# A change to a kernel

A Trainium2 kernel in raw Bass. Each change is traced through the code before it is run; then its result is given, and at the end why.

## The inputs

From the reference program:

~~~python
D_MODEL = 1024
BATCH = 1
SEQ = 256
DEPTH = 2
N_MIXERS = 2
N_RET_LAYERS = (DEPTH + 1) // 2
N_MLA_LAYERS = DEPTH // 2
ROPE_BASE = 10000.0
NORM_EPS = 1e-6
RET_HEADS = 4
RET_QK_DIM = D_MODEL // RET_HEADS
RET_V_DIM = 2 * RET_QK_DIM
RET_WIDTH = RET_HEADS * RET_V_DIM
RET_CHUNK = 128
MLA_HEADS = 16
MLA_NOPE = 128
MLA_ROPE = 64
MLA_V = 128
Q_LORA = 3 * D_MODEL // 4
KV_LORA = D_MODEL // 4
MLA_WIDTH = MLA_HEADS * MLA_V
Q_BLOCK = 128
PLE_DIM = 256
DEPTH_2 = 1
CONV_CH = D_MODEL // 2
CONV_K = 31
CONV_GROUPS = 8
POOL_CH = D_MODEL // 2
POOL_WINDOWS = (2, 4, 8, 16)
N_POOL_GROUPS = len(POOL_WINDOWS)
POOL_GROUP_CH = POOL_CH // N_POOL_GROUPS
POOL_GROUP_OUT = D_MODEL // N_POOL_GROUPS
N_BRANCH = 2
COL_A_VAL = CONV_CH
COL_A_GATE = 2 * CONV_CH
COL_POOL = 2 * CONV_CH + POOL_CH
COL_GATE_A = COL_POOL + D_MODEL
IN_COLS = COL_POOL + N_BRANCH * D_MODEL
D_FF = ((8 * D_MODEL // 3 + 127) // 128) * 128
FFN_K = 3
ALPHA = (2.0 * DEPTH_2) ** 0.25
LN_EPS = 1e-5
def setup_inputs(seed=0):
    out = dict(first_inputs(seed))
    for name, value in second_inputs(seed + 1).items():
        if name != "x":
            out[name + "_2"] = value
    return out
def setup_inputs(seed=0):
    import zlib
    import numpy as np
    out = dict(_drawn_inputs(seed))
    spreads = {}
    factors = {'post_norm_g': 2.781,
     'ret_gn_g': 3.234,
     'mla_q_norm_g': 5.723,
     'mla_kv_norm_g': 3.746,
     'b_ada_2': 8.0,
     'w_dw_a_2': 3.903,
     'b_dw_a_2': 8.0,
     'ln_a_g_2': 35.102,
     'ln_a_b_2': 64.0,
     'w_pw_a_2': 3.651,
     'pool_scale_2': 64.0,
     'ln1_b_2': 2.856,
     'b_dw_f_2': 27.409,
     'ln2_b_2': 2.832}
    for name, (base, spread) in spreads.items():
        noise = np.random.default_rng([zlib.crc32(name.encode()), seed]).standard_normal(out[name].shape)
        drawn = base * np.exp(spread * noise) if base else spread * noise
        out[name] = __import__('jax').numpy.asarray(drawn.astype(out[name].dtype))
    for name, factor in factors.items():
        out[name] = (out[name] * factor).astype(out[name].dtype)
    return out
~~~

## The kernel

This version passes the check below. Parts that the changes do not touch are left out, as marked.

~~~python
from contextlib import ExitStack
import numpy as np
import concourse.bass as bass
from concourse import mybir
F32 = mybir.dt.float32
F32R = mybir.dt.float32r
I32 = mybir.dt.int32
ALU = mybir.AluOpType
AX_X = mybir.AxisListType.X
ACT = mybir.ActivationFunctionType
P = 128
T = 256
D = 1024
DT = D // P
RING = 4
SLOT_PAD, ROW_AT, STRIP_HI, STRIP_LO = 64, 0, 16, 48
# ... lines 17 to 21 left out
WINDOWS = (2, 4, 8, 16)
FF_TILES = 22
SCALE = (MLA_NOPE + MLA_ROPE) ** -0.5
ALPHA = 2.0 ** 0.25
# ... lines 26 to 28 left out
COLS = {}
# ... lines 30 to 41 left out
B_MIN = B_PG0 + 8
B_MG = B_MIN + 9
# ... lines 44 to 51 left out
B_PW = B_POOL + 1
B_WO = B_PW + 4
B_UP = B_WO + 8
B_DN = B_UP + 2 * FF_TILES
# ... lines 56 to 85 left out
def program(nc, x_in, pre_in, p_in, pos_in, cols_in, rows_in, mask_in, tri_in, cnt_in, ident_in, ada_in, c_row, g_rows, w, out):
    ctx = ExitStack()
    with ctx:
        def sb(name, shape, dt=F32):
            return ctx.enter_context(nc.sbuf_tensor(name, shape, dt))
        def sem(name):
            return ctx.enter_context(nc.semaphore(name))
# ... lines 93 to 98 left out
        X = sb("X", [P, 2, D])
        H = sb("H", [P, DT, 2, T], F32R)
        Y = sb("Y", [P, FF_TILES, 2, T], F32R)
        S = sb("S", [P, 4, 2, T], F32R)
# ... lines 103 to 105 left out
        Z = sb("Z", [P, DT, T])
        G = sb("G", [P, 16, T])
        praw = sb("praw", [P, 2, T])
        WK = sb("WK", [P, 20, T])
        TAB = sb("TAB", [P, 4, T])
        maskd = sb("maskd", [P, RET_HEADS, T])
        tri = sb("tri", [P, 3 * P])
        cnt = sb("cnt", [P, 4, 16])
# ... lines 114 to 127 left out
        ve = sb("ve", [P, 2, 2])
        rts = sb("rts", [P, 2, 2])
        pb = sb("pb", [P, 2])
# ... lines 131 to 137 stand in the diff
        WT = flat(Z[:]).rearrange("p (t d) -> p t d", t=2)
        ROW_A, ROW_B, ROW_C, ROW_D = (flat(G[:, 4 * n:4 * n + 4, :]) for n in range(4))
        ROW_G1, ROW_G2 = flat(maskd[:]), flat(TAB[:])
        SQ = WK[:, 8:16, :]
        Q, K = WK[:, 0:2, :], WK[:, 2:4, :]
        V = WK[:, 4:8, :].rearrange("p a t -> p (a t)").rearrange("p (t v) -> p t v", t=2)
        AT = WK[:, 16:18, :].rearrange("p a t -> p (a t)")
# ... lines 145 to 169 left out
        PB = [ctx.enter_context(nc.psum_tensor(f"bank{i}", [P, 1024], F32)) for i in range(4)]
        bank = [PB[i // 2][:, 512 * (i % 2):512 * (i % 2) + 512] for i in range(8)]
        GA, GD = bank[0:2], bank[2:4]
# ... lines 173 to 175 left out
        lo_done, hi_done, pe_done = sem("lo_done"), sem("hi_done"), sem("pe_done")
# ... lines 177 to 183 left out
        in_cols, in_pos, in_const, in_p = sem("in_cols"), sem("in_pos"), sem("in_const"), sem("in_p")
        in_x, in_x1, in_ident, in_pre = sem("in_x"), sem("in_x1"), sem("in_ident"), sem("in_pre")
        row_a, row_b, row_c, row_d = sem("row_a"), sem("row_b"), sem("row_c"), sem("row_d")
# ... lines 187 to 192 left out
        tok_done, row_sq, row_root, row_var = sem("tok_done"), sem("row_sq"), sem("row_root"), sem("row_var")
        pow_step, act_root, ssq_half = sem("pow_step"), sem("act_root"), sem("ssq_half")
        dve_step, wt_ready, turned_psum, turn_hi, turn_lo = (sem("dve_step"), sem("wt_ready"), sem("turned_psum"),
                                                              sem("turn_hi"), sem("turn_lo"))
        shifted_a, shifted_d = sem("shifted_a"), sem("shifted_d")
        ln1_done, final = sem("ln1_done"), sem("final")
# ... lines 199 to 214 left out
        conv_tap, act_conv, convh_ready, conv_ready, aff = ([sem(f"conv_tap{c}") for c in range(4)], sem("act_conv"), sem("convh_ready"),
                                                             sem("conv_ready"), sem("aff"))
        merged_t, merged_hi, merged_lo, pads = sem("merged_t"), sem("merged_hi"), sem("merged_lo"), sem("pads")
# ... lines 218 to 223 stand in the diff
            return cols[:, bass.ds(t + COLS[name], 1)] if not isinstance(t, int) else col(name, t)
        PARTNER = [p ^ 16 for p in range(32)]
        def pair(a, t):
# ... lines 227 to 229 left out
        def parts_of(b, n=1024):
            if b in KEPT:
                k = KEPT.index(b)
                a = Y[:, 4 * k:4 * k + 4, :, :].rearrange("p k c t -> p (k c t)")
                return a[:, 0:n], a[:, 1024:1024 + n]
            h, l = (ROW_AT, ROW_AT) if row_block(b) else (STRIP_HI, STRIP_LO)
            return whi[:, b % RING, h:h + n], wlo[:, b % RING, l:l + n]
# ... lines 237 to 242 left out
        def tok(t):
            return slice(P * t, P * t + P)
        def quad(b, q):
            return b[:, 512 * q:512 * q + 512].rearrange("p (k m) -> p k m", k=4)
        def over(a, n):
            return a.unsqueeze(1).to_broadcast([P, n, T])
# ... lines 249 to 258 stand in the diff
        def _(sp):
            def load(base, src, n, per=0, i=0):
                s = base % RING
                sp.wait_ge(lo_done, base + 1 + per * i)
                sp.dma_start(raw[:, s, 0:n], src).then_inc(raw_loaded[s], 16)
            def load_loop(base, name, count, per, first=0):
                blocks, n = w[name], w[name].shape[2]
                with sp.Fori(0, count) as i:
                    for j in range(per):
                        load(base + j, blocks[bass.ds(per * i + first + j, 1)].rearrange("b p n -> p (b n)"), n, per, i)
            def load_some(base, name, j0, j1):
                blocks, n = w[name], w[name].shape[2]
                for j in range(j0, j1):
                    load(base + j, blocks[j], n)
            def load_spare(b, src):
                sp.dma_start(spare_in(SPARE[b]), src).then_inc(spare_loaded[SPARE[b]], 16)
            def load_plain(base, name, j0, j1):
                for j in range(j0, j1):
                    sp.wait_ge(pe_done, base + j + 1)
                    load(base + j, w[name][j], 1024)
            def load_plain_loop(base, name, count, per):
                with sp.Fori(0, count) as i:
                    for j in range(per):
                        sp.wait_ge(pe_done, base + j + 1 + per * i)
# ... lines 283 to 285 left out
            def store_gate(n):
                sp.wait_ge(mod_done, 5 * n + 5)
                sp.dma_start(g_rows[n], mod[:, 16 + 24 * n:24 + 24 * n]).then_inc(g_stored, 16)
            def load_gate(n, dst, loaded):
                sp.wait_ge(g_stored, 16 * n + 16)
                sp.dma_start(dst, g_rows[n].rearrange("p t -> (p t)").partition_broadcast(P)).then_inc(loaded, 16)
            def load_row(dst, r, loaded):
                sp.dma_start(dst, rows_in[r].partition_broadcast(P)).then_inc(loaded, 16)
            sp.dma_start(X[:, 0, :], x_in[:, 0, :]).then_inc(in_x, 16)
            sp.dma_start(X[:, 1, :], x_in[:, 1, :]).then_inc(in_x1, 16)
            load_some(B_HEAD, "head", 0, 2)
            sp.dma_start(cols[:], cols_in).then_inc(in_cols, 16)
            sp.dma_start(posi, pos_in.partition_broadcast(P)).then_inc(in_pos, 16)
# ... lines 299 to 372 left out
        def _(pe):
            mm = nc.tensor.matmul
            def products(base, parts, per=0, i=0, before=(), done=1):
                s = base % RING
                pe.wait_ge(lo_done, base + RING + 1 + per * i)
                for n, (t, a, o, start, stop) in enumerate(parts):
                    if n < len(before) and before[n]:
                        pe.wait_ge(*before[n])
                    hi = whi[:, s, STRIP_HI + t * P:STRIP_HI + t * P + P]
                    lo = wlo[:, s, STRIP_LO + t * P:STRIP_LO + t * P + P]
                    mm(o, hi, a[:, 0, :], start=start, stop=False)
                    mm(o, hi, a[:, 1, :], start=False, stop=False)
                    last = mm(o, lo, a[:, 0, :], start=False, stop=stop)
                if done:
                    last.then_inc(pe_done, 1)
            def plain_strip(base, o, t, before=(), done=1):
                s = base % RING
                pe.wait_ge(raw_loaded[s], raw_count(base))
                for k in range(8):
# ... lines 392 to 394 left out
                    last = mm(o[:, tok(t)], raw[:, s, c], WT[:, t, c], start=(k == 0), stop=(k == 7))
                if t == 1:
                    last.then_inc(pe_done, done)
            def plain_strips(one, two, t, before):
                for base, _ in (one, two):
                    pe.wait_ge(raw_loaded[base % RING], raw_count(base))
                for k in range(8):
                    pe.wait_ge(*before[k])
                    c = slice(k * P, k * P + P)
                    last = mm(one[1][:, tok(t)], raw[:, one[0] % RING, c], WT[:, t, c], start=(k == 0), stop=(k == 7))
# ... lines 405 to 407 left out
            def plain_tokens(base, o, per=0, i=0):
                s = base % RING
                pe.wait_ge(raw_loaded[s], raw_count(base) + 16 * (per // RING) * i)
                for k in range(8):
                    c = slice(k * P, k * P + P)
                    last = mm(o.rearrange("p (t m) -> p t m", t=2), raw[:, s, c], WT[:, :, c], start=(k == 0), stop=(k == 7))
                last.then_inc(pe_done, 1)
# ... lines 415 to 426 left out
            def loaded(base):
                pe.wait_ge(lo_done, base + RING + 1)
            def row_products(base, o, t, a, k0, start, stop, ks=(0, 1)):
                hi, lo = parts_of(base)
                for k in ks:
                    c = slice(512 * k, 512 * k + 512)
                    mm(o, a[:, k0 + k, 0, tok(t)], hi[:, c], start=start and k == 0, stop=False)
                    mm(o, a[:, k0 + k, 0, tok(t)], lo[:, c], start=False, stop=False)
                    last = mm(o, a[:, k0 + k, 1, tok(t)], hi[:, c], start=False, stop=stop and k == 1)
                return last
            def half(n, t, h):
                return PB[n + t][:, 512 * h:512 * h + 512]
            def token_pass(base, t, h, a, j0, n, before=(), flip=0):
                for j in range(j0, n):
                    b = base + n * h + j
                    if t == 0:
                        loaded(b)
                    if j < len(before) and before[j]:
                        pe.wait_ge(*before[j])
                    last = row_products(b, half(2, t, h ^ flip), t, a, 2 * j, j == 0, j == n - 1)
                    if t == 1:
# ... lines 448 to 453 stand in the diff
                    loaded(b)
                    if j < len(before) and before[j]:
                        pe.wait_ge(*before[j])
                    row_products(b, half(2, 0, h ^ flip), 0, a, 2 * j, j == 0, j == n - 1)
                    row_products(b, half(2, 1, h ^ flip), 1, a, 2 * j, j == 0, j == n - 1).then_inc(pe_done, 1)
            def hold(b, n):
                for _ in range(n):
                    mm(b[:, 0:P], ones[:], ones[:], start=True, stop=True)
            def turn_tile(u, t, src, b, qs=(0, 1)):
                for q in qs:
                    pe.wait_ge(wt_ready, 2 * (u + t) + q + 1)
                    for k in range(4):
                        last = nc.tensor.transpose(b[:, 512 * q + P * k:512 * q + P * k + P],
                                                   src[:, t, 512 * q + P * k:512 * q + P * k + P], ident[:])
                    last.then_inc(turned_psum, 1)
            def tile_waits(u, t):
                return [(turn_lo, 2 * (u + t) + 1), None, (turn_lo, 2 * (u + t) + 2)]
            def conv_mean():
                pe.wait_ge(conv_sum, 2)
                mm(M2[:, 0:T], ones[:], CS[:, 0, :], start=True, stop=True).then_inc(mean_psum, 1)
            def conv_squares():
                pe.wait_ge(conv_sum, 3)
                for k in range(2):
                    last = mm(M3[:, 0:T], ones[:], SQ[:, k, :], start=(k == 0), stop=(k == 1))
                last.then_inc(stat_ready, 1)
# ... lines 479 to 526 left out
            def head_rest(n0, i):
                pe.wait_ge(groot, i + n0 + 1)
                for j in range(4):
# ... lines 530 to 532 left out
                    for k in range(2):
                        kk = 2 * j + k
                        c = slice(512 * k, 512 * k + 512)
                        for t, o in ((0, M0), (1, M1)):
# ... lines 537 to 539 left out
                            last = mm(o, Hl[:, kk, tt], whi[:, s, c], start=False, stop=(kk == 7))
# ... lines 541 to 545 left out
                for d in range(2):
                    last = mm(M2[:, T:T + P], K[:, d, P:T], Q[:, d, P:T], start=(d == 0), stop=(d == 1))
# ... lines 548 to 553 left out
                for t in range(4):
# ... lines 555 to 557 left out
                    last = mm(o[:, P:T], V[:, 1, c], AT[:, T:T + P], start=False, stop=True)
# ... lines 559 to 602 left out
            def group(o, i, gates):
# ... lines 604 to 615 left out
                for k in range(2):
                    c = slice(512 * k, 512 * k + 512)
                    for t, v in ((0, M0), (1, M1)):
# ... lines 619 to 621 left out
                        last = mm(v, Sl[:, 2 + k, tt], whi[:, s, c], start=False, stop=(k == 1))
# ... lines 623 to 626 left out
                def gate_strip(j, k0=0, k1=8):
                    if k1 - k0 < 8:
                        if k0 == 0:
                            pe.wait_ge(act_free, at(A_GRP + 5 + j, 6))
                        products(base + 8 + j, [(k, H[:, k, :, :], halves(GA[j])[0], k == 0, k == 7) for k in range(k0, k1)],
                                 done=int(k1 == 8))
# ... lines 633 to 729 left out
            for j in range(3, 8):
# ... lines 731 to 734 left out
                strip(B_WA + j, halves(b)[j % 2], H, before=h_waits(U_LNA) if j == 3 else ())
# ... lines 736 to 759 left out
            for j in range(4):
# ... lines 761 to 763 left out
                    pe.wait_ge(dve_free, V_POOL + 2 + j - 1)
                b = bank[j]
                products(B_PW + j, [(4 * n + k, Y[:, k, :, :], halves(b)[n], k == 0, k == 3)
# ... lines 767 to 773 stand in the diff
            up = [halves(free_a(A_UP + j // 2))[j % 2] for j in range(4)]
            plain_strips((B_UP, up[0]), (B_UP + 2, up[2]), 0, [(shifted_a, k + 13) for k in range(8)])
            plain_strip(B_UP + 1, up[1], 0)
            plain_strip(B_UP + 3, up[3], 0)
            turn_tile(U_LNB, 1, WT, PB[3])
            plain_strips((B_UP, up[0]), (B_UP + 2, up[2]), 1,
                         [(shifted_a, k + 21) for k in range(4)] + [(shifted_d, k + 5) for k in range(4)])
            plain_strip(B_UP + 1, up[1], 1, done=2)
            plain_strip(B_UP + 3, up[3], 1)
            strips_a(B_UP + 4, A_UP + 2, 10, U_LNB)
# ... lines 784 to 790 stand in the diff
            def split(base, n=1024, per=0, i=0):
                b = base + AHEAD
                if b >= B_END:
# ... lines 794 to 799 left out
                if b not in KEPT:
                    act.wait_ge(pe_done, used_first(b) + per * i)
                activation(parts_of(b + (per * i if isinstance(i, int) else 0), n)[0], block_in(b, n), ACT.Copy).then_inc(hi_done, 1)
            def used(base, per=0, i=0):
                act.wait_ge(pe_done, base + RING + 1 + per * i)
# ... lines 805 to 810 left out
            def table(func):
                activation(warm[:, tables[0]:tables[0] + 1], ones[:, 0:1], func)
                tables[0] += 1
            sums = [0]
            def square_sum(src, o, total):
                sums[0] += 1
                activation(o, src, ACT.Square, accum_out=total).then_inc(row_sq, 1)
            def row_root_of(t, src, size, offset):
                activation(rts[:, t, 0:1], src, ACT.Sqrt, bias=offset, scale=1.0 / size).then_inc(act_root, 1)
            def first_half(t):
                act.wait_ge(row_sq, sums[0])
                activation(pb[:, t:t + 1], ssq[:, t, 0:1], ACT.Identity, bias=eps[:, 0:1], scale=1.0 / D).then_inc(ssq_half, 1)
# ... lines 823 to 826 left out
            def var_root(n, t):
                act.wait_ge(row_var, n)
# ... lines 829 to 835 left out
            def shift_part(u, t, q, b, gain, offset):
                zt = WT[:, t, :].rearrange("p (k m) -> p k m", k=8)
                act.wait_ge(turned_psum, 2 * (u + t) + q + 1)
                for k in range(4 * q, 4 * q + 4):
                    activation(zt[:, k, :], b[:, P * k:P * k + P], ACT.Identity, bias=mod[:, offset + k:offset + k + 1],
                               scale=mod[:, gain + k:gain + k + 1]).then_inc(shifted_a, 1)
# ... lines 842 to 849 left out
            def out_rows(base, k, ada0, n, flip=0):
                def square_half(t, h):
                    c0 = 512 * (h ^ flip)
# ... lines 853 to 915 left out
            def p_hi(layer):
                act.wait_ge(in_p, 16 * layer + 16)
                activation(Sh[:, 0:2, :], praw[:], ACT.Copy).then_inc(ph_ready, 1)
# ... lines 919 to 945 left out
            activation(siluc[:], col("c", 0, 8), ACT.Silu).then_inc(silu_c, 1)
            table(ACT.Sin)
# ... lines 948 to 956 stand in the diff
            activation(TAB[:, 0:2, :], rt, ACT.Sin).then_inc(trig_ready, 1)
            act.wait_ge(c_stored, 16)
            act.dma_start(crow[:], c_row.rearrange("p t -> (p t)").partition_broadcast(P)).then_inc(c_loaded, 16)
            act.wait_ge(lo_done, RING + B_HEAD + 5)
            def head(i, more):
                load_ada(0, 4, i)
                load_ada(1, 4, i)
                for j in range(3, 12):
# ... lines 965 to 976 left out
                    if j == 11:
                        act.wait_ge(gstat, i + 1)
                        activation(root[:], GA[0][:, 0:T], ACT.Sqrt, bias=col("rms_eps"), scale=1.0 / RET_V).then_inc(groot, 1)
                evac(B_HEAD + 11, 1, SG[:, 2:4, :], ACT.Silu, 12, i)
# ... lines 981 to 983 left out
                activation(dyn(Yh, 4 * i, 4), YF, ACT.Copy).then_inc(yh_ready, 1)
                if more:
# ... lines 986 to 991 stand in the diff
            p_hi(0)
            out_rows(B_RO, K_RO, 16, 0, 1)
# ... lines 994 to 1002 left out
            table(ACT.Sigmoid)
            act.wait_ge(tok_done, K_PG0 + 1)
            sigmoid(0, 0, 0, X_PLE0)
            square_x(0, 0, X_PLE0 + 1)
            act.wait_ge(tok_done, K_PG0 + 2)
# ... lines 1008 to 1026 left out
            def qkv_hi(t):
                hi_quad(U_QKV, t, 0, PB[2 + t], ((0, 2), (2, 2)),
                        {0: S[:, 2:4, 0, tok(t)], 2: Y[:, 16:18, 0, tok(t)]})
                hi_quad(U_QKV, t, 1, PB[2 + t], dst={0: Y[:, 18:22, 0, tok(t)]})
            for j in range(1, 5):
                split(B_MIN + j)
            act.wait_ge(tok_done, K_MIN + 2)
# ... lines 1034 to 1036 left out
            used(B_MIN + 7)
            qkv_squares(1)
            p_hi(1)
# ... lines 1040 to 1052 stand in the diff
                base = B_GRP + 12 * o
                def at(n, per):
                    return n + per * o + per * i
                def exps(h):
                    act.wait_ge(s_bias, at(h + 1, 4))
                    s = h % 2
                    activation(SM[:, s, 0:P], SM[:, s, 0:P], ACT.Exp, bias=small[:, s, 2:3], scale=SCALE,
                               accum_out=small[:, s, 4:5]).then_inc(s_exp, 1)
                    activation(SM[:, s, P:P + T], SM[:, s, P:P + T], ACT.Exp, bias=small[:, s, 3:4], scale=SCALE,
# ... lines 1062 to 1209 left out
            def up_pass(o, i):
                def conv_start(f):
                    used(B_UP + 4 * o + 2 * f + 1, 4, i)
                    for n in range(2):
                        x = 4 * i + 4 * o + 2 * f + n
                        activation(CV[:, 2 * f + n, :], GA[f][:, T * n:T * n + T], ACT.Identity,
                                   bias=dcol("bdwf", x), scale=dcol("dwf", x + 2 * 44)).then_inc(cv0, 1)
# ... lines 1217 to 1236 left out
            hidden_hi(11, FF_TILES - 2)
            for j in range(2, 15):
                split(B_DN + j)
# ... lines 1240 to 1247 stand in the diff
            stt = nc.vector.scalar_tensor_tensor
            ts = nc.vector.tensor_scalar
            def split(base, n=1024, per=0, i=0):
# ... lines 1251 to 1253 left out
                hi, lo = parts_of(b + (per * i if isinstance(i, int) else 0), n)
                dve.wait_ge(hi_done, b + 1 + per * i)
                tt(lo, block_in(b, n), f32(hi), ALU.subtract).then_inc(lo_done, 1)
            def used(base, per=0, i=0):
                dve.wait_ge(pe_done, base + RING + 1 + per * i)
# ... lines 1259 to 1265 left out
            def mod_add(x, k, n, per, i):
                dve.wait_ge(ada_used, x + 2 + per * i)
                if per == 0:
                    at, bias = mod[:, k:k + n], col("bada", k, n)
                else:
                    at, bias = mod[:, bass.ds(k + per * i, n)], cols[:, bass.ds(COLS["bada"] + k + per * i, n)]
                tt(at, macc[:, 0:n], bias, ALU.add).then_inc(mod_done, 1)
            def rope(b, ta, tb, cos, dst, tmp_n, free_sem, free_n, ready, ready_n, per=(0, 0, 0), i=0, frees=1):
# ... lines 1274 to 1277 left out
                tt(dst[:, 0, :], ta[:, 0, :], tb[:, 1, :], ALU.subtract).then_inc(ready, 1)
                tt(dst[:, 1, :], tb[:, 0, :], ta[:, 1, :], ALU.add).then_inc(ready, 1)
                dve.wait_ge(ready, ready_n + per[2] * i)
            steps = [0]
            def step(op):
                steps[0] += 1
                op.then_inc(dve_step, 1)
                dve.wait_ge(dve_step, steps[0])
# ... lines 1286 to 1290 left out
            def pre_rows(t, row):
                for h in range(2):
                    c = slice(512 * h, 512 * h + 512)
                    stt(WT[:, t, c], X[:, t, c], rs[:, t, 0:1], row[:, c], ALU.mult, ALU.mult).then_inc(wt_ready, 1)
            def post_rows(n, t, row):
                inverse_of(n, t)
                step(stt(WT[:, t, :], PB[2 + t][:], rs[:, t, 0:1], row, ALU.mult, ALU.mult))
                for h in range(2):
                    c = slice(512 * h, 512 * h + 512)
                    tt(X[:, t, c], X[:, t, c], WT[:, t, c], ALU.add).then_inc(wt_ready, 1)
            def lo_quad(u, t, q, b, parts=((0, 4),), hi=None, lo=None):
                dve.wait_ge(turn_hi, 2 * (u + t) + q + 1)
                for k, n in parts:
                    h = H[:, 4 * q + k:4 * q + k + n, 0, tok(t)] if hi is None else hi[k]
                    o = H[:, 4 * q + k:4 * q + k + n, 1, tok(t)] if lo is None else lo[k]
                    op = tt(o, quad(b, q)[:, k:k + n, :], f32(h), ALU.subtract)
# ... lines 1307 to 1310 left out
            def update(n, h, t, x0):
                dve.wait_ge(sig_ready, x0 + n + 1)
                c = slice(512 * h, 512 * h + 512)
                step(tt(SGT[:, n % 2, :], SGT[:, n % 2, :], PB[t][:, c], ALU.mult))
# ... lines 1315 to 1322 stand in the diff
                else:
                    root_of(n)
                for h in range(2):
                    c = slice(512 * h, 512 * h + 512)
                    ts(WT[:, t, c], X[:, t, c], mv[:, t, 0:1], rs[:, t, 0:1], ALU.subtract, ALU.mult).then_inc(wt_ready, 1)
            def shift_quad(u, t, b, gain, offset):
                zt = WT[:, t, :].rearrange("p (k m) -> p k m", k=8)
                dve.wait_ge(turned_psum, 2 * (u + t) + 2)
                for k in range(4, 8):
                    ts(zt[:, k, :], b[:, P * k:P * k + P], mod[:, gain + k:gain + k + 1],
                       mod[:, offset + k:offset + k + 1], ALU.mult, ALU.add).then_inc(shifted_d, 1)
            def skip_split(n):
                nc.vector.memset(prime[:, 0:1], 0.0).then_inc(lo_done, n)
            def shifted_lo(u, t):
                zt = WT[:, t, :].rearrange("p (k m) -> p k m", k=8)
                for q in range(2):
                    c = slice(4 * q, 4 * q + 4)
                    dve.wait_ge(turn_hi, 2 * (u + t) + q + 1)
                    tt(H[:, c, 1, tok(t)], zt[:, c, :], f32(H[:, c, 0, tok(t)]), ALU.subtract).then_inc(turn_lo, 1)
            def gated_half(t, h, row):
                c = slice(512 * h, 512 * h + 512)
                step(tt(WT[:, t, c], PB[2 + t][:, c], row[:, c], ALU.mult))
            def residual_half(t, h, row):
                gated_half(t, h, row)
                added_half(t, h)
# ... lines 1348 to 1351 left out
            def out_rows(base, ada0, n_root, row, loaded):
# ... lines 1353 to 1359 left out
                dve.wait_ge(row_a, loaded)
# ... lines 1361 to 1406 left out
            for t in range(2):
                inverse_of(t + 1, t)
                for h in range(2):
                    c = slice(512 * h, 512 * h + 512)
                    ts(WT[:, t, c], X[:, t, c], rs[:, t, 0:1], None, ALU.mult).then_inc(wt_ready, 1)
# ... lines 1412 to 1431 left out
            chained(ts(rk[:, 0, :], rt[:, 0, :], 1.0 / TWO_PI, 0.25, ALU.mult, ALU.add))
            chained(ts(rk[:, 1, :], rt[:, 1, :], 1.0 / TWO_PI, None, ALU.mult))
            chained(ts(rk, rk, ROUND, None, ALU.add))
            chained(ts(rk, rk, ROUND, None, ALU.subtract))
            split(B_HEAD + 1)
            for c in TURN:
                chained(stt(rt, rk, -c, rt, ALU.mult, ALU.add))
            chained(ts(rt[:, 0, :], rt[:, 0, :], float(np.float32(np.pi / 2)), None, ALU.add))
# ... lines 1440 to 1446 stand in the diff
                               ALU.mult, ALU.mult)
                used(B_HEAD + 1, 12, i)
                rope(GD[0], TA, TB, 0, Q, 1, dve_free, V_HEAD + 3, rope_ready, 2, (2, 2, 4), i)
                for j in range(3, 12):
# ... lines 1451 to 1467 left out
                    if j == 10:
# ... lines 1469 to 1474 left out
                        tt(pair(SQ, 0), pair(SQ, 0), pair(SQ, 1), ALU.add).then_inc(gsum, 1)
                        dve.wait_ge(gsum, 2 * i + 1)
                        tt(SQ[:, 0, :], SQ[:, 0, :], SQ[:, 1, :], ALU.add).then_inc(gsum, 1)
# ... lines 1478 to 1556 left out
            def group(o, i, gates):
# ... lines 1558 to 1582 left out
                for j in range(8 + gates):
# ... lines 1584 to 1591 left out
                    if j == 4:
# ... lines 1593 to 1600 left out
                        tt(QR, ta, tb, ALU.add).then_inc(qr_ready, 2)
# ... lines 1602 to 1628 left out
                dve.wait_ge(act_free, at(A_GRP + 2 + (5 if gates == 4 else 6), 6))
                gate_head(2)
                gate_head(3)
# ... lines 1632 to 1637 stand in the diff
            dve.wait_ge(mod_done, 9)
            for g in (1, 4):
                ts(mod[:, 8 * g:8 * g + 8], mod[:, 8 * g:8 * g + 8], 1.0, None, ALU.add).then_inc(mod_one, 1)
# ... lines 1641 to 1645 left out
            half_stats(1, 1)
            variance(1)
# ... lines 1648 to 1659 left out
            def taps(c, ks, i=0, per=0):
                for k in ks:
                    x = CI[:, c, bass.ds(k + per * i, T)]
                    w_tap = dcol("dwa", CONV_K * c + k + per * i)
                    if per == 0 and k == 0:
                        dve.wait_ge(dve_free, V_WA + c + 3)
                        ts(CT[:, c, :], x, w_tap, col("bdwa", c), ALU.mult, ALU.add).then_inc(conv_tap[c], 1)
                    else:
                        dve.wait_ge(conv_tap[c], k + per * i)
                        total = CO if per == 0 and k == CONV_K - 1 else CT
                        stt(total[:, c, :], x, w_tap, CT[:, c, :], ALU.mult, ALU.add).then_inc(conv_tap[c], 1)
# ... lines 1671 to 1745 left out
            for p in range(2):
                dve.wait_ge(convh_ready, p + 1)
                tt(pair(Yl, p), pair(Z, p), f32(pair(Yh, p)), ALU.subtract).then_inc(conv_ready, 1)
            split(B_WG + 15)
            split(B_POOL)
            def merge(p, n):
# ... lines 1752 to 1754 left out
                tt(pair(Z, p), pair(Z, p), pair(G, 4 + p), ALU.add).then_inc(merged_t, 1)
            def merged_low(p):
                dve.wait_ge(merged_hi, p + 1)
                tt(pair(Hl, p), pair(Z, p), f32(pair(Hh, p)), ALU.subtract).then_inc(merged_lo, 1)
# ... lines 1759 to 1775 left out
            split(B_WO)
            merged_low(3)
            for j in range(1, 4):
                split(B_WO + j)
            used(B_WO + 3)
            dve.wait_ge(row_g1, 16)
            def residual(t, h):
                c = slice(512 * h, 512 * h + 512)
                gated_half(t, h, ROW_G1)
# ... lines 1785 to 1794 stand in the diff
                step(stt(X[:, t, :], X[:, t, :], mv[:, t, 0:1], ROW_A, ALU.subtract, ALU.mult))
                step(stt(X[:, t, :], X[:, t, :], rs[:, t, 0:1], ROW_B, ALU.mult, ALU.add))
                half_stats(t, 0)
# ... lines 1798 to 1804 stand in the diff
            used(B_WO + 7)
            gated_half(1, 1, ROW_G1)
# ... lines 1807 to 1819 left out
            def hidden_lo(n, k):
                dve.wait_ge(fh_ready, n)
                tt(dyn(Yl, k, 2), FF, f32(dyn(Yh, k, 2)), ALU.subtract).then_inc(fl_ready, 1)
            def up_pass(o, i):
                def older_taps(f):
                    for k in (1, 0):
                        for n in range(2):
# ... lines 1827 to 1833 left out
                            stt(CV[:, c, :], UPAD[:, c, k:k + T], dcol("dwf", 4 * i + 4 * o + c + 44 * k), CV[:, c, :],
                                ALU.mult, ALU.add).then_inc(cv_step, 1)
# ... lines 1836 to 1853 left out
            for j in range(2, 13):
                split(B_DN + j)
            used(B_DN + 10)
            dve.wait_ge(row_g2, 16)
# ... lines 1858 to 1882 stand in the diff
            def chained(op):
                step[0] += 1
                op.then_inc(pool_step, 1)
                pool.wait_ge(pool_step, step[0])
            def angle(op):
                step[0] += 1
                op.then_inc(mla_step, 1)
                pool.wait_ge(mla_step, step[0])
            gts, gtt = nc.gpsimd.tensor_scalar, nc.gpsimd.tensor_tensor
# ... lines 1892 to 1896 left out
            def row_root_of(t, n=1):
                gtt(rs[:, t, 0:n], ve[:, t, 0:n], mhalf[:, 0:n], ALU.pow).then_inc(row_root, 1)
            def first_half(n, t):
                pool.wait_ge(row_sq, n)
                gts(ve[:, t, 1:2], ssq[:, t, 0:1], 1.0 / D, RMS_EPS, ALU.mult, ALU.add).then_inc(pow_step, 1)
# ... lines 1902 to 1912 left out
            def root_of_variance(n, t, eps):
                pool.wait_ge(row_var, n)
# ... lines 1915 to 1926 left out
            for c in TURN:
                angle(gts(mp, mk, -c, None, ALU.mult))
                angle(gtt(mt, mt, mp, ALU.add))
            angle(gts(mt[:, 0, :], mt[:, 0, :], float(np.float32(np.pi / 2)), None, ALU.add))
            gts(mt, mt, PI_IN, -PI_IN, ALU.min, ALU.max).then_inc(mla_arg, 1)
            step[0] = 0
# ... lines 1933 to 1938 left out
            root_of_variance(1, 0, LN_EPS)
            root_of_variance(2, 1, LN_EPS)
# ... lines 1941 to 1946 stand in the diff
                while shift < window:
                    lo = 2 * shift - 1
                    dst = W1[:, n % 2, :]
                    chained(gtt(dst[:, lo:16 + T], src[:, lo:16 + T], src[:, lo - shift:16 + T - shift], ALU.add))
                    src, shift, n = dst, 2 * shift, n + 1
                chained(gtt(src[:, 16:32], src[:, 16:32], cnt[:, g, :], ALU.mult))
# ... lines 1953 to 1958 stand in the diff
    return a.reshape(a.shape[0] // P, P, a.shape[1] // P, P)
def _strips(a, kts=None):
# ... lines 1961 to 1971 left out
def kernel(x, p, positions, pre_norm_g, post_norm_g, ret_w_in, ret_gn_g, ret_w_out, mla_w_in, mla_q_norm_g,
# ... lines 1973 to 2025 left out
    tri = cat([diagonal, np.zeros((P, P), f), diagonal], axis=1)
    cnt = np.stack([n / np.minimum(np.arange(16) + 1, n) for n in WINDOWS]).astype(f)
    cnt = np.ascontiguousarray(np.broadcast_to(cnt, (P, 4, 16)))
# ... lines 2029 to 2051 left out
~~~

## The check

Each version is built for the chip and then run in the instruction-level simulator with its race detector on. The run must end, and the outputs must be finite and agree with the reference within bounds. A version can fail by a data race, a semaphore race, a deadlock, NaN or inf, wrong values, a read of memory that it has not written, or a refusal by the build. The simulator fills memory that was never written with NaN and refuses most reads of bytes that still belong to an earlier tile.

## Change 1, to the kernel above

~~~diff
--- before.py
+++ after.py
@@ -131,7 +131,8 @@
         eps = sb("eps", [P, 2])
         mhalf = sb("mhalf", [P, 2])
         rs = sb("rs", [P, 2, 2])
-        bst = sb("bst", [P, 2, 12])
+        bst = sb("bst", [P, 2, 24])
+        centre = sb("centre", [P, 2])
         mv = sb("mv", [P, 2, 2])
         def flat(a):
             return a.rearrange("p a t -> p (a t)")
@@ -218,6 +219,8 @@
         cv0, cv_step, gg_ready = sem("cv0"), sem("cv_step"), sem("gg_ready")
         f_ready, fh_ready, fl_ready = sem("f_ready"), sem("fh_ready"), sem("fl_ready")
         stored = sem("stored")
+        quarter_done, centre_ready, scaled, pool_out, pool_final = (sem("quarter_done"), sem("centre_ready"), sem("scaled"),
+                                                                    sem("pool_out"), sem("pool_final"))
         def col(name, t=0, n=1):
             return cols[:, COLS[name] + t:COLS[name] + t + n]
         def dcol(name, t):
@@ -249,10 +252,12 @@
         def f32(a):
             return a.bitcast(F32)
         block = ctx.enter_context(nc.Block())
-        OUT_PARTS = ((0, 0, D), (1, 0, 768), (1, 768, D))
+        LEFT, LEFT_1 = slice(0, 256), slice(0, 768)
+        RIGHT, RIGHT_1 = slice(256, D), slice(768, D)
+        OUT_PARTS = ((0, 0, 256, final, 1), (0, 256, D, pool_final, 1), (1, 768, D, pool_final, 2), (1, 0, 768, final, 2))
         def finish(sp):
-            for n, (t, c0, c1) in enumerate(OUT_PARTS):
-                sp.wait_ge(final, n + 1)
+            for t, c0, c1, done, n in OUT_PARTS:
+                sp.wait_ge(done, n)
                 sp.dma_start(out[:, t, c0:c1], X[:, t, c0:c1]).then_inc(stored, 16)
             sp.wait_ge(stored, 16 * len(OUT_PARTS))
         @block.sync
@@ -448,6 +453,25 @@
                         last.then_inc(pe_done, 1)
                 if t == 0:
                     last.then_inc(tok_done, 1)
+            def quarter_pass(base, t, a, j0, n):
+                for q in range(2):
+                    o = half(2, t, 1)[:, T * q:T * q + T]
+                    for j in range(j0, n):
+                        b = base + n + j
+                        if t == 0 and q == 0:
+                            loaded(b)
+                        hi, lo = parts_of(b)
+                        for k in range(2):
+                            kk, c = 2 * j + k, slice(512 * k + T * q, 512 * k + T * q + T)
+                            mm(o, a[:, kk, 0, tok(t)], hi[:, c], start=kk == 0, stop=False)
+                            mm(o, a[:, kk, 0, tok(t)], lo[:, c], start=False, stop=False)
+                            last = mm(o, a[:, kk, 1, tok(t)], hi[:, c], start=False, stop=kk == 2 * n - 1)
+                        if t == 1 and q == 1:
+                            last.then_inc(pe_done, 1)
+                    if q == 0:
+                        last.then_inc(quarter_done, 1)
+                    elif t == 0:
+                        last.then_inc(tok_done, 1)
             def both_tokens(base, h, a, n, j1, before=(), flip=0, j0=0):
                 for j in range(j0, j1):
                     b = base + n * h + j
@@ -767,7 +791,7 @@
                                     for n in range(2) for k in range(4)],
                          before=((conv_ready, 1), None, (conv_ready, 2)) if j == 0 else ())
             both_tokens(B_WO, 0, H, 4, 4, [(merged_lo, j + 1) for j in range(4)])
-            token_pass(B_WO, 0, 1, H, 0, 4)
+            quarter_pass(B_WO, 0, H, 0, 4)
             token_pass(B_WO, 1, 1, H, 0, 4)
             hold(GA[0], 14)
             turn_tile(U_LNB, 0, WT, PB[2])
@@ -784,7 +808,7 @@
             both_tokens(B_DN, 0, Y, 11, 11, [(fl_ready, j + 1) for j in range(11)])
             both_tokens(B_DN, 1, Y, 11, 7)
             token_pass(B_DN, 0, 1, Y, 7, 11)
-            token_pass(B_DN, 1, 1, Y, 7, 11)
+            quarter_pass(B_DN, 1, Y, 7, 11)
         @block.scalar
         def _(act):
             activation = nc.scalar.activation
@@ -948,9 +972,6 @@
             act.wait_ge(silu_c, 1)
             act.dma_start(c_row, siluc[:]).then_inc(c_stored, 16)
             act.dma_start(maskd[:], mask_in).then_inc(in_const, 16)
-            act.dma_start(tri[:], tri_in).then_inc(in_const, 16)
-            act.dma_start(cnt[:], cnt_in).then_inc(in_const, 16)
-            act.dma_start(praw[:], p_in[0]).then_inc(in_p, 16)
             split(B_HEAD + 1)
             split(B_HEAD + 2)
             act.wait_ge(trig_arg, 1)
@@ -986,6 +1007,9 @@
                     split(B_HEAD + 14, 1024, 12, i)
             with act.Fori(0, RET_HEADS - 1) as i:
                 head(i, True)
+            act.dma_start(tri[:], tri_in).then_inc(in_const, 16)
+            act.dma_start(cnt[:], cnt_in).then_inc(in_const, 16)
+            act.dma_start(praw[:], p_in[0]).then_inc(in_p, 16)
             head(RET_HEADS - 1, False)
             act.wait_ge(mla_arg, 1)
             activation(TAB[:, 2:4, :], mt, ACT.Sin).then_inc(trig_ready, 1)
@@ -1040,13 +1064,14 @@
             split(B_MIN + 8)
             qkv_hi(0)
             split(B_MG)
+            table(ACT.Silu)
             qkv_hi(1)
             act.wait_ge(trig_ready, 2)
             def gate_evac_one(base, f, g, per=0, i=0):
                 used(base, per, i)
                 activation(dyn(G, g, 1), GA[f][:, 0:T].unsqueeze(1), ACT.Silu).then_inc(act_free, 1)
+            gate_evac_one(B_MG, 0, 0)
             split(B_MG + 1)
-            gate_evac_one(B_MG, 0, 0)
             gate_evac_one(B_MG + 1, 1, 1)
             act.wait_ge(lo_done, RING + B_PG0 + 8)
             def group(o, i, gates):
@@ -1240,8 +1265,13 @@
             table(ACT.Sqrt)
             for j in range(15, 19):
                 split(B_DN + j)
+            def scale(t, c):
+                act.wait_ge(centre_ready, t + 1)
+                activation(X[:, t, c], X[:, t, c], ACT.Identity, bias=centre[:, t:t + 1], scale=rs[:, t, 0:1]).then_inc(scaled, 1)
             var_root(7, 0)
+            scale(0, RIGHT)
             var_root(8, 1)
+            scale(1, RIGHT_1)
         @block.vector
         def _(dve):
             tt = nc.vector.tensor_tensor
@@ -1315,8 +1345,15 @@
                 tt(X[:, t, c], X[:, t, c], SGT[:, n % 2, :], ALU.add).then_inc(x_ready, 1)
             def half_stats(t, h):
                 step(nc.vector.bn_stats(bst[:, t, 6 * h:6 * h + 6], X[:, t, 512 * h:512 * h + 512]))
-            def variance(t):
-                nc.vector.bn_aggr(mv[:, t, :], bst[:, t, :]).then_inc(row_var, 1)
+            def quarter_stats(t, q):
+                step(nc.vector.bn_stats(bst[:, t, 6 * q:6 * q + 6], X[:, t, T * q:T * q + T]))
+            def residual_quarter(t, q, row):
+                c = slice(T * q, T * q + T)
+                step(tt(WT[:, t, c], PB[2 + t][:, c], row[:, c], ALU.mult))
+                step(stt(X[:, t, c], X[:, t, c], ALPHA, WT[:, t, c], ALU.mult, ALU.add))
+                quarter_stats(t, q)
+            def variance(t, n=2):
+                nc.vector.bn_aggr(mv[:, t, :], bst[:, t, 0:6 * n]).then_inc(row_var, 1)
             def centred_rows(n, t, on_act=False):
                 if on_act:
                     inverse_of(n, t)
@@ -1440,7 +1477,7 @@
             ts(rt, rt, PI_IN, -PI_IN, ALU.min, ALU.max).then_inc(trig_arg, 1)
             split(B_HEAD + 2)
             dve.wait_ge(trig_ready, 1)
-            dve.wait_ge(in_const, 16 * 3)
+            dve.wait_ge(in_const, 16)
             def head(i, more):
                 def gated(t, b):
                     return stt(YF[:, t, :], b[:, T * (t % 2):T * (t % 2) + T], dcol("gn", 4 * i + t), SG[:, t, :],
@@ -1632,6 +1669,7 @@
                 dve.wait_ge(mo_gated, at(5, 4))
                 dve.wait_ge(yh_ready, RET_HEADS + o + i + 1)
                 tt(dyn(Yl, 4 * i + 4 * o, 4), YG, f32(dyn(Yh, 4 * i + 4 * o, 4)), ALU.subtract).then_inc(y_ready, 1)
+            dve.wait_ge(in_const, 16 * 3)
             with dve.Fori(0, 3) as i:
                 group(0, i, 4)
             group(3, 0, 2)
@@ -1785,10 +1823,13 @@
                 step(stt(X[:, t, c], X[:, t, c], ALPHA, WT[:, t, c], ALU.mult, ALU.add))
             residual(0, 0)
             split(B_WO + 4)
-            half_stats(0, 0)
+            quarter_stats(0, 0)
+            quarter_stats(0, 1)
+            dve.wait_ge(quarter_done, 1)
+            residual_quarter(0, 2, ROW_G1)
             residual(1, 0)
             def first_norm(n, t):
-                variance(t)
+                variance(t, 4 - 2 * t)
                 if t == 0:
                     half_stats(1, 0)
                 inverse_of(n, t)
@@ -1798,7 +1839,7 @@
                 half_stats(t, 1)
                 variance(t)
             dve.wait_ge(tok_done, K_WO + 1)
-            residual_half(0, 1, ROW_G1)
+            residual_quarter(0, 3, ROW_G1)
             dve.wait_ge(row_a, 48)
             dve.wait_ge(row_b, 32)
             first_norm(7, 0)
@@ -1858,25 +1899,29 @@
             residual_half(0, 0, ROW_G2)
             for j in range(13, 16):
                 split(B_DN + j)
-            residual_half(1, 0, ROW_G2)
+            gated_half(1, 0, ROW_G2)
+            step(stt(X[:, 1, 0:512], X[:, 1, 0:512], ALPHA, WT[:, 1, 0:512], ALU.mult, ALU.add))
+            quarter_stats(1, 0)
+            quarter_stats(1, 1)
             for j in range(16, 19):
                 split(B_DN + j)
-            def last_norm(n, t):
-                variance(t)
+            def last_norm(n, t, c):
                 inverse_of(n, t)
-                for part, c0, c1 in OUT_PARTS:
-                    if part == t:
-                        c = slice(c0, c1)
-                        step(stt(X[:, t, c], X[:, t, c], mv[:, t, 0:1], ROW_C[:, c], ALU.subtract, ALU.mult))
-                        stt(X[:, t, c], X[:, t, c], rs[:, t, 0:1], ROW_D[:, c], ALU.mult, ALU.add).then_inc(final, 1)
+                stt(centre[:, t:t + 1], mv[:, t, 0:1], -1.0, rs[:, t, 0:1], ALU.mult, ALU.mult).then_inc(centre_ready, 1)
+                step(stt(X[:, t, c], X[:, t, c], mv[:, t, 0:1], ROW_C[:, c], ALU.subtract, ALU.mult))
+                stt(X[:, t, c], X[:, t, c], rs[:, t, 0:1], ROW_D[:, c], ALU.mult, ALU.add).then_inc(final, 1)
             dve.wait_ge(tok_done, K_DN + 1)
             residual_half(0, 1, ROW_G2)
             dve.wait_ge(row_c, 32)
             dve.wait_ge(row_d, 16)
-            last_norm(11, 0)
+            variance(0)
+            last_norm(11, 0, LEFT)
+            dve.wait_ge(quarter_done, 2)
+            residual_quarter(1, 2, ROW_G2)
             used(B_DN + 21)
-            residual_half(1, 1, ROW_G2)
-            last_norm(12, 1)
+            residual_quarter(1, 3, ROW_G2)
+            variance(1, 4)
+            last_norm(12, 1, LEFT_1)
         @block.gpsimd
         def _(pool):
             step = [0]
@@ -1941,6 +1986,7 @@
             pool.wait_ge(dve_free, V_WA + 3)
             nc.gpsimd.memset(U[:, :, 0:16], 0.0).then_inc(pads, 1)
             pool.wait_ge(pads, 1)
+            pool.wait_ge(in_const, 16 * 3)
             pool.wait_ge(act_free, A_WP + 2 + 2)
             for g, window in enumerate(WINDOWS):
                 src, shift, n = U[:, g, :], 1, 0
@@ -1953,6 +1999,15 @@
                 chained(gts(src[:, 16:16 + T], src[:, 16:16 + T], 1.0 / window, None, ALU.mult))
                 gtt(PO[:, g, :], src[:, 16:16 + T], U[:, g, 16:16 + T], ALU.subtract).then_inc(pooled, 1)
                 pool.wait_ge(pooled, g + 1)
+            def weighted(n, t, c):
+                pool.wait_ge(scaled, t + 1)
+                gtt(X[:, t, c], X[:, t, c], ROW_C[:, c], ALU.mult).then_inc(pool_out, 1)
+                pool.wait_ge(pool_out, n)
+                gtt(X[:, t, c], X[:, t, c], ROW_D[:, c], ALU.add).then_inc(pool_final, 1)
+            pool.wait_ge(row_c, 32)
+            pool.wait_ge(row_d, 16)
+            weighted(1, 0, RIGHT)
+            weighted(2, 1, RIGHT_1)
 def _features(a):
     return np.ascontiguousarray(a.T.reshape(-1, P, a.shape[0]).transpose(1, 0, 2))
 def _tiles(a):
~~~

### Trace

1. The hunks, in order.
   - `bst` grows to 24 columns per token tile, and `centre` [P,2] is new.
   - Five semaphores are new: `quarter_done`, `centre_ready`, `scaled`, `pool_out`, `pool_final`.
   - `OUT_PARTS` becomes four stores that wait on `final` or `pool_final`.
   - PE gains `quarter_pass`, which replaces one `token_pass` at B_WO (t=0) and one at B_DN (t=1).
   - ACT moves the `tri`, `cnt` and `praw` loads after three heads, adds `table(ACT.Silu)` and moves one `gate_evac_one` ahead of a split. It also gains `scale`.
   - DVE gains `quarter_stats`, `residual_quarter`, a parametrised `variance` and a changed `last_norm`. Its `in_const` wait is split into 16 and 48.
   - Pool gains an `in_const` wait and `weighted`.

2. Space: `bst` adds 2·12·4 = 96 bytes per partition and `centre` adds 8. The growth is small.

3. Can `in_const` at 16 be met by the wrong DMA? Only `mask_in` is issued before the ACT loop. `tri` and `cnt` are issued after three `head(i, True)` trips. Each trip waits `gstat` at i+1 on ACT. That statistic is formed on PE from the SQ sums, which DVE makes inside its own head, after `dve.wait_ge(in_const, 16)`. The exact PE lines are left out, but the printed chain (`gsum` on DVE, `gstat` on ACT) puts the mask's arrival before the later issues. The readers of `cnt` on Pool and of the `group` constants on DVE now have waits for 48. `p_hi(0)` keeps its wait `in_p` 16, so `praw` is covered.

4. Does the moved `gate_evac_one(B_MG, 0, 0)` close a cycle? It waits for B_MG on PE, whose strip was split at an earlier base. The later split serves block B_MG+1+AHEAD. No printed line makes B_MG depend on that split, and the number of `act_free` increments is unchanged. The extra `table` call uses one more column of `warm`, whose width is left out, so nothing is concluded from it.

5. `quarter_pass(B_WO, 0, H, 0, 4)`: `o = half(2, t, 1)[:, T * q:T * q + T]`.
   - With n=2, t=0, h=1, `half` is PB[2][:, 512:1024]: 512 fp32, exactly one 2 KiB bank, the list's bank[5].
   - q=0 takes PB[2] columns 512..767 and q=1 takes 768..1023, both in that bank, on all 128 partitions.
   - For q=0, kk runs 0..7, with start at kk=0 and stop at kk=7, three matmuls each, 24 in all. The last increments `quarter_done` to 1. Then q=1 opens with start at kk=0.

6. Does the second start damage the first quarter's sum? It clears the written bits of the whole bank, not the data, and the q=0 group has finished accumulating. The values in 512..767 survive.

7. At B_DN with t=1, j runs 7..10, so kk runs 14..21. `both_tokens(B_DN, 1, Y, 11, 7)` opened the bank over all 512 columns at j=0. `start=kk == 0` is never true here, and stop falls at kk=21 in each quarter. `pe_done` rises once per j, in q=1 only, so the four blocks stay held through both quarters. The count matches the old four increments, and `used(B_DN + 21)` is met by the last.

8. Who reads the bank, and when? DVE has `dve.wait_ge(quarter_done, 1)` followed by `residual_quarter(0, 2, ROW_G1)`, which contains `tt(WT[:, t, c], PB[2 + t][:, c], row[:, c], ALU.mult)` with c = 512..767. This is a VectorE read of bank[5]. PE, after incrementing `quarter_done`, goes straight on to the 24 q=1 matmuls into columns 768..1023 of the same bank[5]. Is there a wait on PE between the two quarters? In `quarter_pass` the only wait is `loaded(b)`, guarded by `if t == 0 and q == 0`. For q=1 there is none. Does DVE wait for q=1 before this read? `dve.wait_ge(tok_done, K_WO + 1)`, which q=1 raises, comes only after `residual_quarter(0, 2, ...)`, `residual(1, 0)` and the definition of `first_norm`. So nothing orders the read against the writes, in either direction.

9. Are disjoint columns enough? The Trainium skill's PSUM page says TensorE writes and VectorE accesses to one bank and quadrant collide even at different addresses, raise `PSUM_COLLISION` and may return wrong data. Guarding must therefore be by bank and quadrant. All four quadrants are shared here. Could DVE be late enough to miss the window? Before the wait it has `residual(0, 0)`, a split and two `quarter_stats`. Those might delay it, but no semaphore expresses that, so the accesses stay unordered.

10. The same pattern stands at the tail. `quarter_pass(B_DN, 1, Y, 7, 11)` raises `quarter_done` to 2 after q=0 and then runs 4·2·3 = 24 matmuls into PB[3][:, 768:1024]. DVE waits `quarter_done` 2 and reads PB[3][:, 512:768], before `used(B_DN + 21)`. This is bank[7], again unordered.

11. The old code, in comparison, read a half only after `tok_done` or `used` for the complete bank, and `half` maps each h to its own bank. `gate_evac_one` reads one half-bank strip per bank. The discipline is broken only by the quarter split.

12. The tail on ACT and Pool. `scale(0, RIGHT)` rewrites X[:,0,256:1024] while DVE works on 0:256, so the regions are disjoint. `centre_ready` follows the read of `rs` and `mv`. Then `scaled`, `pool_out` and `pool_final` chain ACT, the Pool multiply, the Pool add and the store. For t=1 the split is at 768. The algebra is (x·rs − mv·rs)·C + D, equal to DVE's (x − mv)·C·rs + D. Each store waits for its own part: `final` 1, `pool_final` 1, `pool_final` 2, `final` 2.

13. Statistics: t=0 in `first_norm` uses `4 - 2 * t` = 4 quarters, filled by q=0..3 before it. t=1 uses two halves. In the tail t=0 uses two halves and t=1 uses four quarters. The counts agree, and each aggregation sees equal group sizes.

14. Weighing: the constant loads, the DMA counts and the tail chain hold on the printed lines. The fault met first is at B_WO, where PE writes and DVE reads one PSUM bank with no ordering. It recurs at B_DN. No earlier failure is visible. The forecast is a data race through a PSUM bank conflict.

Verdict before the run: it fails with a data race (chance of passing: 17 in 100).

### Result

The version failed with a data race.

~~~text
PsumBankConflict: PSUM bank conflict (core 0): DVE READ(bank2) and the earlier PE WRITE(bank2) both use PSUM bank 5, partitions 0-31, and nothing orders them: the earlier instruction is PE instruction #3662 and engine DVE is only synchronized with PE instructions through #3643.
Prior Instruction I-3792 :  PE Matmult out=[dt.float32@bank2_set+768:[[1024, 128], [1, 256]]] in=[dt.float32r@whi_set+1344:[[4352, 128], [1, 256]], dt.float32r@H_set+3072:[[4096, 128], [1, 128]]] start_tensor_calc=False stop_tensor_calc=False tile_size=(128, 128) tile_position=(0, 0) 
Current Instruction I-7077 : DVE TensorTensor wait:S[quarter_done]>=1 out=[dt.float32@Z_set+512:[[2048, 128], [1, 256]]] in=[dt.float32@bank2_set+512:[[1024, 128], [1, 256]], dt.float32@maskd_set+512:[[1024, 128], [1, 256]]] op=AluOpType.mult  update:S[dve_step]++1
~~~

## Why change 1 failed

Another version passed the same check. Against the failing version:

~~~diff
--- before.py
+++ after.py
@@ -453,19 +453,22 @@
                         last.then_inc(pe_done, 1)
                 if t == 0:
                     last.then_inc(tok_done, 1)
+            def quarter(t, q):
+                return half(2, t, 1)[:, 0:T] if q == 0 else GD[0][:, 0:T]
+            def quarter_products(base, j, t, q, a, n):
+                hi, lo = parts_of(base + n + j)
+                for k in range(2):
+                    o, kk, c = quarter(t, q), 2 * j + k, slice(512 * k + T * q, 512 * k + T * q + T)
+                    mm(o, a[:, kk, 0, tok(t)], hi[:, c], start=kk == 0, stop=False)
+                    mm(o, a[:, kk, 0, tok(t)], lo[:, c], start=False, stop=False)
+                    last = mm(o, a[:, kk, 1, tok(t)], hi[:, c], start=False, stop=kk == 2 * n - 1)
+                return last
             def quarter_pass(base, t, a, j0, n):
                 for q in range(2):
-                    o = half(2, t, 1)[:, T * q:T * q + T]
                     for j in range(j0, n):
-                        b = base + n + j
                         if t == 0 and q == 0:
-                            loaded(b)
-                        hi, lo = parts_of(b)
-                        for k in range(2):
-                            kk, c = 2 * j + k, slice(512 * k + T * q, 512 * k + T * q + T)
-                            mm(o, a[:, kk, 0, tok(t)], hi[:, c], start=kk == 0, stop=False)
-                            mm(o, a[:, kk, 0, tok(t)], lo[:, c], start=False, stop=False)
-                            last = mm(o, a[:, kk, 1, tok(t)], hi[:, c], start=False, stop=kk == 2 * n - 1)
+                            loaded(base + n + j)
+                        last = quarter_products(base, j, t, q, a, n)
                         if t == 1 and q == 1:
                             last.then_inc(pe_done, 1)
                     if q == 0:
@@ -806,7 +809,11 @@
             plain_strip(B_UP + 3, up[3], 1)
             strips_a(B_UP + 4, A_UP + 2, 10, U_LNB)
             both_tokens(B_DN, 0, Y, 11, 11, [(fl_ready, j + 1) for j in range(11)])
-            both_tokens(B_DN, 1, Y, 11, 7)
+            for j in range(7):
+                loaded(B_DN + 11 + j)
+                row_products(B_DN + 11 + j, half(2, 0, 1), 0, Y, 2 * j, j == 0, False)
+                quarter_products(B_DN, j, 1, 0, Y, 11)
+                quarter_products(B_DN, j, 1, 1, Y, 11).then_inc(pe_done, 1)
             token_pass(B_DN, 0, 1, Y, 7, 11)
             quarter_pass(B_DN, 1, Y, 7, 11)
         @block.scalar
@@ -1349,7 +1356,8 @@
                 step(nc.vector.bn_stats(bst[:, t, 6 * q:6 * q + 6], X[:, t, T * q:T * q + T]))
             def residual_quarter(t, q, row):
                 c = slice(T * q, T * q + T)
-                step(tt(WT[:, t, c], PB[2 + t][:, c], row[:, c], ALU.mult))
+                src = PB[2 + t][:, 512:512 + T] if q == 2 else GD[0][:, 0:T]
+                step(tt(WT[:, t, c], src, row[:, c], ALU.mult))
                 step(stt(X[:, t, c], X[:, t, c], ALPHA, WT[:, t, c], ALU.mult, ALU.add))
                 quarter_stats(t, q)
             def variance(t, n=2):
~~~

`quarter_pass` sets `o = half(2, t, 1)[:, T * q:T * q + T]`, so for t=0 both quarters lie in PB[2] columns 512 to 1023, PSUM bank 5. The last q=0 matmul raises `quarter_done`; PE then runs the 24 q=1 matmuls without a wait. DVE, released by `quarter_done` 1, reads columns 512 to 767 in `residual_quarter(0, 2, ROW_G1)`. The named write, I-3792 at bank2_set+768, is PE #3662, 19 past #3643, the last that DVE is synchronised with: the hi matmul of kk=6 in q=1. The columns are disjoint, the bank is shared.

The deciding rule, from the message and the Trainium skill's PSUM page, is that two engines must be ordered per bank and quadrant, not per address. Before the change each half was read behind a wait that covered its whole pass, such as `tok_done` at `K_WO + 1`.

The repair sends q=1 to `GD[0]`, bank 2, through `quarter` and `quarter_products`, and `residual_quarter` reads it there. The rewritten B_DN loop opens that second accumulation in bank 2, which t=1 needs. This cures the conflict. On a chip it harms too: the PSUM page reports `PSUM_COLLISION` and wrong reads even at disjoint columns, whenever the accesses overlap in time (not run).

The trace in hindsight. Step 8 decided it: no PE wait between the quarters, and DVE released by `quarter_done`. The message names exactly that pair, in bank 5. Step 9 closed the excuse of disjoint columns. 

Recounts hold: 24 matmuls per quarter at B_WO and at B_DN, kk 14 to 21 there, 96 bytes for `bst`.

The second fault of step 10, bank 7 at B_DN, was not reached in the run; the passing version lacks it, since q=1 writes `GD[0]`. Step 3 leans on left-out PE lines, and step 4 partly on left-out ones. The repair's hunks leave the moved loads and the ACT/Pool tail untouched and it passed, which settles those doubts for the checker only.

To carry over. When a PSUM pass is split so that a reader starts on the first part early, map each part to its physical bank: if the matrix engine goes on writing the same bank and quadrant after the signal, disjoint columns do not protect the read.
